# A change to a kernel

A Trainium2 kernel in raw Bass. Each change is traced through the code before it is run; then its result is given, and at the end why.

## The inputs

From the reference program:

~~~python
D_MODEL = 1024
BATCH = 1
SEQ = 256
DEPTH = 2
DEC_BATCH = 1
DEC_SEQ = 512
PAST_LEN = 128
PLE_DIM = 256
HG_WIDTH = D_MODEL // 2
HG_HEADS = 4
HG_DK = HG_WIDTH // HG_HEADS
HG_DV = HG_WIDTH // HG_HEADS
HG_CHUNK = 64
LB_FLOOR = 1e-30
DA_WIDTH = D_MODEL // 2
DA_HEADS = 4
DA_DV = DA_WIDTH // DA_HEADS
DA_DH = DA_DV // 2
Q_BLOCK = 128
D_FF = 2816
CONV_W = 3
ROPE_THETA = 10000.0
EPS = 1e-6
IN_COLS = 5 * HG_WIDTH + 3 * DA_WIDTH + 2 * D_MODEL
kernel_name = "hybrid_hgrn2_diffattn_encoder"
_drawn_inputs = setup_inputs
def setup_inputs(seed: int = 0) -> dict:
    key = jax.random.key(seed)
    ks = jax.random.split(key, 24)
    def nrm(k, shape, s):
        return s * jax.random.normal(k, shape, jnp.float32)
    def gain(k, shape):
        return 1.0 + 0.05 * jax.random.normal(k, shape, jnp.float32)
    return {
        "x_prompt": nrm(ks[0], (BATCH, SEQ, D_MODEL), 1.0),
        "x_sample": nrm(ks[1], (DEC_BATCH, DEC_SEQ, D_MODEL), 1.0),
        "p_prompt": nrm(ks[2], (DEPTH, BATCH, SEQ, PLE_DIM), 1.0),
        "p_sample": nrm(ks[3], (DEPTH, DEC_BATCH, DEC_SEQ, PLE_DIM), 1.0),
        "w_in": nrm(ks[4], (DEPTH, D_MODEL, IN_COLS), D_MODEL ** -0.5),
        "hgrn_lb_logits": nrm(ks[5], (DEPTH, 2, HG_WIDTH), 0.1),
        "hgrn_gnorm": gain(ks[6], (DEPTH, HG_DV)),
        "diff_lambda": nrm(ks[7], (DEPTH, 4, DA_DH), 0.1),
        "diff_subln": gain(ks[8], (DEPTH, DA_DV)),
        "w_branch_a": nrm(ks[9], (DEPTH, HG_WIDTH, D_MODEL), HG_WIDTH ** -0.5),
        "w_branch_b": nrm(ks[10], (DEPTH, DA_WIDTH, D_MODEL), DA_WIDTH ** -0.5),
        "w_out": nrm(ks[11], (DEPTH, D_MODEL, D_MODEL), D_MODEL ** -0.5),
        "norm_mix_pre": gain(ks[12], (DEPTH, D_MODEL)),
        "norm_mix_post": gain(ks[13], (DEPTH, D_MODEL)),
        "w_up": nrm(ks[14], (DEPTH, D_MODEL, 2 * D_FF), D_MODEL ** -0.5),
        "conv_w": nrm(ks[15], (DEPTH, CONV_W, 2 * D_FF), CONV_W ** -0.5),
        "conv_b": nrm(ks[16], (DEPTH, 2 * D_FF), 0.01),
        "w_down": nrm(ks[17], (DEPTH, D_FF, D_MODEL), D_FF ** -0.5),
        "norm_ffn_pre": gain(ks[18], (DEPTH, D_MODEL)),
        "norm_ffn_post": gain(ks[19], (DEPTH, D_MODEL)),
        "w_ple": nrm(ks[20], (DEPTH, PLE_DIM, D_MODEL), PLE_DIM ** -0.5),
        "w_ple_gate": nrm(ks[21], (DEPTH, D_MODEL, D_MODEL), D_MODEL ** -0.5),
        "norm_ple": gain(ks[22], (DEPTH, D_MODEL)),
    }
def setup_inputs(seed=0):
    import zlib
    import numpy as np
    out = dict(_drawn_inputs(seed))
    spreads = {}
    factors = {'hgrn_lb_logits': 21.666, 'conv_b': 5.339}
    for name, (base, spread) in spreads.items():
        noise = np.random.default_rng([zlib.crc32(name.encode()), seed]).standard_normal(out[name].shape)
        drawn = base * np.exp(spread * noise) if base else spread * noise
        out[name] = jnp.asarray(drawn.astype(out[name].dtype))
    for name, factor in factors.items():
        out[name] = (out[name] * factor).astype(out[name].dtype)
    return out
~~~

## The kernel

This version passes the check below. Parts that the changes do not touch are left out, as marked.

~~~python
import math
from contextlib import ExitStack
import concourse.bass as bass
from concourse import mybir
ALU = mybir.AluOpType
ACT = mybir.ActivationFunctionType
F32 = mybir.dt.float32
F32R = mybir.dt.float32r
U8 = mybir.dt.uint8
AX_X = mybir.AxisListType.X
P = 128
DEPTH = 2
TP, TS = 256, 512
T = TP + TS
NT = T // P
D = 1024
KD = D // P
HW = 512
NH = 4
DA_DH = 64
# ... lines 21 to 33 left out
ISLOTS = 2048
HP, QR = P // 2, P // 4
GROUPS = ((0, 1), (2, 4), (5, 6), (3, 7))
TOKEN_U = 3
ZROWS = 6
IN_UNITS = [(0, TOKEN_U), (0, 0), (0, 1), (0, 2)] + [(h, u) for h in range(1, NH) for u in range(4)] + [(None, u) for u in range(2 * NH)]
N_IN = len(IN_UNITS)
# ... lines 41 to 46 stand in the diff
U_WO = 28
U_UP = 32
U_DN = 54
N_DN = 42
U_PE = U_DN + N_DN
U_PG = U_PE + 2
N_UNITS = U_PG + 4
# ... lines 54 to 69 left out
    def __init__(self, sem, names, credit=0):
        self.sem, self.names, self.n, self.credit = sem, list(names), len(names), credit
# ... lines 72 to 166 left out
def build(nc, x_in, p_in, w_in, lb_logits, gnorm, lam_in, subln, w_a, w_b, w_out, n_mix_pre, n_mix_post,
          w_up, conv_p, w_down, n_ffn_pre, n_ffn_post, w_ple, w_ple_gate, n_ple, ident_in, masks_in,
          rope_in, out):
    with ExitStack() as ctx:
# ... lines 171 to 205 left out
        wrows, wr_off, _ = put("wrows", [P, 2, D], F32)
        rope = put("rope", [P, 2, T], F32, wr_off)[0]
        hn = keep("hn", [P, D])
        O2, o2_off, _ = put("O2", [P, NT, P], F32)
        gst = (hn, keep("gst1", [P, T]))
        hn2 = put("hn2", [P, D], F32, o2_off)[0]
        hw = (hn, hn2)
        raw = keep("raw", [P, 2, ISLOTS])
        whi = keep("whi", [P, 2, ISLOTS], F32R)
        wlo = keep("wlo", [P, 2, ISLOTS], F32R)
        X, x_off, _ = put("X", [P, NT, D], F32)
        lamb, lbs = X[:, 1, :], X[:, 2, 0:64]
        hT_hi, h_off, _ = put("hT_hi", [P, KD, T], F32R)
        hT_lo, _, h_end = put("hT_lo", [P, KD, T], F32R)
        m_off = place[0]
        prod, _, m_end = put("prod", [P, 2, 2, HF, TH], F32)
# ... lines 222 to 245 left out
        HN = put("HN", [P, KD, T], F32, m_off)[0]
# ... lines 247 to 253 left out
        mT_hi, mT_lo, GT, BT1, BT2 = stack(m_off, m_end, [
            ("mT_hi", [P, KD, T], F32R), ("mT_lo", [P, KD, T], F32R), ("GT", [P, 2, 2, T], F32),
            ("BT1", [P, T], F32), ("BT2", [P, T], F32)])
        Y0w = put("Y0w", [P, NT, 512], F32, m_off + 2 * KD * T * 4)[0]
        TMP = put("TMP", [P, D], F32, m_off + 2 * KD * T * 4 + NT * 512 * 4)[0]
# ... lines 259 to 264 left out
        TW, BW_ = (put(n, [P, HF, 512], F32, h_off + half * 2 * KD * TH * 4)[0] for n, half in (("TW", 1), ("BW", 0)))
        for half in range(2):
            hG.append(stack(h_off + half * 2 * KD * TH * 4, h_end, [(f"hG{half}_hi", [P, KD, TH], F32R), (f"hG{half}_lo", [P, KD, TH], F32R)]))
# ... lines 268 to 277 left out
        ps = ctx.enter_context(nc.psum_tensor("ps", [P, 8, 512], F32))
# ... lines 279 to 282 left out
        def sem(name):
            return ctx.enter_context(nc.semaphore(name))
        const_ld = sem("constants_loaded")
        id_ld = sem("identity_loaded")
        s_pre = sem("first_row_loaded")
        const_ok = sem("constants_ready")
        lam_exp = sem("lambda_exponentials")
        waited = sem("waited")
# ... lines 291 to 296 stand in the diff
        s_x = [sem(f"x_tiles_loaded_{n}") for n in range(3)]
        s_x0 = [sem(f"first_x_loaded_{t}") for t in range(NT)]
        s_xm = sem("x_loaded_for_ple")
        s_wr = sem("rows_loaded")
# ... lines 301 to 316 left out
        n1 = {e: steps(f"norm1_{e}", first_names(e)) for e in ("act", "dve", "pool", "pe")}
# ... lines 318 to 332 left out
        ab_act = steps("ab_act", [f"h{c}" for c in range(KD)])
        ab_dve = steps("ab_dve", [f"l{c}" for c in range(KD)])
# ... lines 335 to 405 left out
        def unit(L, j, i=None, each=2):
            n, half = L * N_UNITS + j, L * ((U_DN + N_UNITS - U_PG) // 2) + (j - (U_PG - U_DN if j >= U_PG else 0)) // 2
            turn = (j + L + (j >= U_PG)) % 2
            return (n, half, j % 2, turn) if i is None else (n + i * each, half + i * (each // 2), j % 2, turn)
# ... lines 410 to 413 left out
        def piece(r, nk=2):
            return view(raw[:], r % 4 * 1024, [[1, nk * 512]])
# ... lines 416 to 430 left out
        def raw_quarter(j, names):
            at = [(U_UP + j) % 2 * ISLOTS + RAW_AT[k] for k in names]
            return view(raw[:], at[0], [[at[-1] - at[0] or 512, len(at)], [1, 512]])
        def sum_operand(name, x, k):
            if name in SUM:
                return SUM[name][x][:, k, :]
            row, half = {"A11": (0, 0), "A12": (4, 0), "S3": (0, 1), "A22": (4, 1)}[name]
            return (hT_hi, hT_lo)[x][:, row + k, half * TH:(half + 1) * TH]
# ... lines 439 to 458 left out
            q, k0, nk = product(n)
            return prod[:, A_OF[q][0], A_OF[q][1], k0:k0 + nk, :]
        def up_out(j, gv, t0, tn):
# ... lines 462 to 467 stand in the diff
            return not gate_unit(j) and IN_UNITS[j][1] == TOKEN_U
        def stored(L, j):
            return entry(L, j) * 16 + 32
# ... lines 471 to 476 left out
        def _(sp):
# ... lines 478 to 480 left out
            sp.dma_start(ident[:], ident_in).then_inc(id_ld, 16)
# ... lines 482 to 484 left out
            for s in (w_lo, w_used):
# ... lines 486 to 488 left out
            def load(u, parts, width=ISLOTS):
                n, _, s, _ = u
                sp.wait_ge(w_lo, n + 1)
                sp.sem_inc(waited, 1)
                at = 0
                for src in parts:
                    cols = width // len(parts)
                    sp.dma_start(raw[:, s, at:at + cols].rearrange("p (k n) -> p k n", n=src.shape[-1]), src)\
                        .then_inc(w_loaded[s], 16 * 2 // len(parts))
                    at += cols
            for L in range(DEPTH):
                for j, (h, u) in enumerate(IN_UNITS):
                    if h is None:
                        load(unit(L, j), [rows(w_in, L, 0, KD, 8 * HW + u * 256, 256)])
                    else:
                        load(unit(L, j), [rows(w_in, L, 0, KD, h * P + g * HW, P) for g in GROUPS[u]])
# ... lines 505 to 516 left out
                for j in range(NFF):
                    load(unit(L, U_UP + j), [rows(w_up, L, 0, KD, j * P + half, P) for half in (0, FF)])
                for r in range(PIECES):
                    if r < 4:
                        sp.wait_ge(w_lo, unit(L, U_UP + NFF - 2 + r // 2)[0] + (1 + CREDIT))
                    elif STREAMED[r - 4] // 6 in SUM_W:
                        sp.wait_ge(dn_dve.sem, dn_dve.at(L, f"T_{STREAMED[r - 4]}"))
                    else:
                        sp.wait_ge(w_lo, unit(L, U_DN + STREAMED[r - 4])[0] + (1 + CREDIT))
# ... lines 526 to 531 left out
                sp.wait_ge(w_lo, unit(L, U_PE + 1)[0] + (1 + CREDIT))
                for c in range(2):
                    for u in range(2):
                        load(unit(L, U_PG + 2 * c + u), [rows(w_ple_gate, L, 4 * u, 4, c * 512, 512)])
# ... lines 536 to 544 stand in the diff
                n = len(chunks) * 3
                i = 0
                for w0, k in chunks:
                    if ready:
                        ready(k)
                    for a, b in PASSES:
                        for (t0, tn), bank in zip(HALVES, banks):
                            ins = mm(ps[:, bank, 0:tn], W[b][:, s, w0:w0 + P], rhs[a][:, k, t0:t0 + tn],
# ... lines 553 to 555 left out
            def token_chunks(lhs, s, chunks, first, last, counter, names, free, ready):
                for i, (w, k) in enumerate(chunks):
                    ready(k)
                    for t in range(NT):
                        if free and first and i == 0:
                            free(t)
                        for q, (a, b) in enumerate(PASSES):
                            end = last and i == len(chunks) - 1 and q == 2
                            ins = mm(ps[:, t, :], lhs[a][:, k, t * P:(t + 1) * P],
# ... lines 565 to 567 left out
                ins.then_inc(w_used, 1)
            def turn_sum(L, i):
# ... lines 570 to 573 left out
                elif i in (4, 5):
# ... lines 575 to 581 left out
            def quarter_product(L, j, name):
# ... lines 583 to 585 left out
                for k in range(4):
                    for i, (x, y) in enumerate(PASSES):
                        ins = mm(ps[:, 4 * (j % 2) + bank, 0:TH], quarter(L, W[y], j, (w,))[:, 0, k * P:(k + 1) * P], sum_operand(a, x, k),
# ... lines 589 to 591 left out
                else:
                    ins.then_inc(w_used, 1)
# ... lines 594 to 642 left out
            def norm_transposes(c, it, ahead=None, after=None, tiles=range(NT), buffers=(hn, hn)):
                for t in tiles:
                    if ahead and t == 0:
                        ahead(0)
                    if ahead and t + 1 < NT:
                        ahead(t + 1)
                    pe.wait_ge(c["dve"].sem, c["dve"].at(it, f"hn{t}"))
                    for h in range(2):
                        if t:
                            pe.wait_ge(c["dve"].sem, c["dve"].at(it, f"lo{t - 1}_{h}"))
                        for k in range(4):
                            ins = nc.tensor.transpose(ps[:, 6 + h, k * P:(k + 1) * P],
                                                      buffers[t % 2][:, (4 * h + k) * P:(4 * h + k + 1) * P], ident[:])
                        ins.then_inc(*c["pe"].step(f"tr{t}_{h}"))
                    if after and t:
                        after(t - 1)
                if after:
                    after(NT - 1)
# ... lines 661 to 704 left out
            def gla_far(it):
                pe.wait_ge(G_dve.sem, G_dve.at(it, "uq7"))
                for i, (s, t) in enumerate(FAR):
# ... lines 708 to 712 left out
                    ins = mm(ps[:, GB[i // 4 * 2], (i % 4) * P:(i % 4 + 2) * P], KS[:, d, s * P:(s + 1) * P],
# ... lines 714 to 716 left out
            def gla_out(it):
                pe.wait_ge(s_v, it * 16 + 16)
                pe.wait_ge(G_act.sem, G_act.at(it, "x8b"))
                for c in range(NT):
                    o = ps[:, GB[c // 4], (c % 4) * P:(c % 4 + 1) * P]
                    others = [(i, s) for i, (s, t) in enumerate(PAIRS) if t == c]
                    mm(o, AT[:, c, :], vN[:, c, :], start=True, stop=False)
                    for n, (i, s) in enumerate(others):
                        ins = mm(o, AX[:, i, :], vN[:, s, :], start=False, stop=(n == len(others) - 1))
                ins.then_inc(*G_pe.step("o"))
            def out_transposes(dve_steps, pe_steps, it, o, banks):
                for c in range(NT):
                    if c in (0, 4):
                        pe.wait_ge(dve_steps.sem, dve_steps.at(it, f"on{3 if c == 0 else 5}"))
                    ins = nc.tensor.transpose(ps[:, banks[c // 4], (c % 4) * P:(c % 4 + 1) * P], o[:, c, :], ident[:])
                    if c in (3, 5):
                        ins.then_inc(*pe_steps.step(f"tro{c // 4}"))
            def att_scores(it, q):
# ... lines 735 to 741 left out
                for m in range(2):
                    rows_ = slice(m * DA_DH, (m + 1) * DA_DH)
                    ins = mm(ps[:, AB[m], 0:kn], QK[rows_, 0, q * P:(q + 1) * P], QK[rows_, 1, k0:k0 + kn], start=True, stop=True)
                ins.then_inc(*A_pe.step(f"sc{q}"))
            def att_turn_weights(it, q):
# ... lines 747 to 749 left out
                elif it:
# ... lines 751 to 754 left out
            def att_values(it, q):
                k0, kn = SEQ_OF[q]
                pe.wait_ge(A_act.sem, A_act.at(it, f"at{q}"))
                if q == 0:
                    pe.wait_ge(s_vd, it * 16 + 16)
                for j in range(kn // P):
# ... lines 761 to 769 stand in the diff
                if t in (3, 5):
                    ins.then_inc(z_mid if t == 3 else w_used, 1)
            def project(w, q, token, banks, gate=False, second_bank=None):
                if q == 0:
                    unit_ready(w)
                b, half = divmod(q, 2)
                if token:
                    for t in ((0, 1), (2, 3), (4,), (5,))[q]:
                        token_tile(w, t, banks)
                    return
                def product(k, i, part):
                    (x, y), (t0, tn), bank = PASSES[i], HALVES[part], banks[b][part]
                    w0 = k * 256 + b * P if gate else b * 1024 + k * P
                    return mm(ps[:, bank, 0:tn], W[y][:, w[3], w0:w0 + P],
                              hT[x][:, k, t0:t0 + tn], start=(k == 0 and i == 0), stop=(k == KD - 1 and i == 2))
                k0 = 4 * half
# ... lines 786 to 793 left out
                for k in range(k0, 4 * half + 4):
# ... lines 795 to 797 left out
                if half:
                    ins.then_inc(z_mid if b == 0 else w_used, 1)
                elif gate and b and w[0] % N_UNITS == N_IN - 1:
                    ins.then_inc(z_last, 1)
            def mixers(L, h):
                it = L * NH + h
                following = h + 1 < NH
                def side(s):
                    for j, q in side_quarters(h, s):
# ... lines 807 to 809 left out
                        elif q == 0 and token_unit(j - 1):
                            pe.wait_ge(z_out, e)
                        elif q % 2 == 0:
# ... lines 813 to 840 left out
                out_transposes(G_out, G_tro, it, O1, (AB[2], GB[0]))
                if following:
                    att_scores(it + 1, 0)
# ... lines 844 to 857 stand in the diff
                        norm_transposes(n1, L, tiles=(t + 2,), buffers=hw)
                if L:
                    pe.wait_ge(pg_act.sem, pg_act.at(L - 1, f"s1_{NT - 1}"))
# ... lines 861 to 868 left out
                for i in range(2):
                    it = L * 2 + i
                    for u in range(2):
                        w = unit(L, U_BR + u, i)
                        unit_ready(w)
                        for b in range(2):
# ... lines 875 to 878 left out
                            ins.then_inc(*(br_pe.step(f"blk{u}") if b == 0 else (w_used, 1)))
                def m_ready(k):
                    pe.wait_ge(br_dve.sem, br_dve.at(L * 2 + k // 4, f"ml{k % 4 // 2}_{k % 2}"))
                for u in range(2):
                    w = unit(L, U_WO + u)
                    unit_ready(w)
                    token_chunks(mT, w[3], [(k, 4 * u + k) for k in range(4)], u == 0, u == 1, wo_pe, [f"a0_{t}" for t in range(NT - 1)],
                                 lambda t: pe.wait_ge(br_dve.sem, br_dve.at(L * 2 + 1, f"tb11_{t // 4}")), m_ready)
                def wo_part(u, t):
# ... lines 888 to 890 left out
                    if t == 0:
                        unit_ready(w)
                    for k in range(4):
                        for q, (a, b) in enumerate(PASSES):
                            ins = mm(ps[:, t, :], mT[a][:, 4 * u + k, t * P:(t + 1) * P], W[b][:, w[3], k * 512:(k + 1) * 512],
                                     start=(u == 0 and k == 0 and q == 0), stop=(u == 1 and k == 3 and q == 2))
                    if t == NT - 1:
                        ins.then_inc(w_used, 1)
                    elif u:
# ... lines 900 to 908 left out
                def up_part(j, b, th):
# ... lines 910 to 918 left out
                    if th:
                        ins.then_inc(*(up_pe.step(f"blk{j}") if b == 0 else (w_used, 1)))
# ... lines 921 to 939 left out
                ins.then_inc(w_used, 1)
# ... lines 941 to 974 left out
                for n in range(N_DN - 2):
# ... lines 976 to 985 left out
                    ins.then_inc(w_used, 1)
# ... lines 987 to 990 left out
                for t in range(HT):
                    for n, nk in ((N_DN - 2, 2), (N_DN - 1, 1)):
# ... lines 993 to 996 left out
                        if t == HT - 1:
                            ins.then_inc(w_used, 1)
# ... lines 999 to 1011 left out
                def e_tile(i):
# ... lines 1013 to 1017 left out
                    if t == 0:
                        unit_ready(unit(L, U_PE + c))
                    for k in range(2):
                        for x, (a, b) in enumerate(PASSES):
                            ins = mm(ps[:, HT + i % HT, :], PT[a][:, k, t * P:(t + 1) * P], ple_ring(L, W[b], c)[:, k * 512:(k + 1) * 512],
                                     start=(k == 0 and x == 0), stop=(k == 1 and x == 2))
                    ins.then_inc(*(pe_pe.step(f"e{i}") if i < 2 * NT - 2 else (w_used, 1)))
                def gate_part(c, u, t):
                    w = unit(L, U_PG + 2 * c + u)
                    if u == 0:
                        if c:
                            pe.wait_ge(pg_act.sem, pg_act.at(L, f"s0_{t}"))
                        elif t < HT:
# ... lines 1031 to 1035 left out
                    if t == 0:
                        unit_ready(w)
                    for k in range(4):
                        for q, (a, b) in enumerate(PASSES):
                            ins = mm(ps[:, t, :], gate_tokens(a, 4 * u + k, t), W[b][:, w[3], k * 512:(k + 1) * 512],
                                     start=(u == 0 and k == 0 and q == 0), stop=(u == 1 and k == 3 and q == 2))
                    if t == NT - 1:
                        ins.then_inc(w_used, 1)
                    elif u:
# ... lines 1045 to 1049 left out
                for c, u, t in ((0, 0, 0), (0, 0, 1), (None, None, 3), (0, 0, 2), (0, 1, 0), (None, None, 4), (0, 1, 1), (0, 1, 2),
# ... lines 1051 to 1054 left out
                    if c is None and u:
                        norm_transposes(n1, L + 1, tiles=(t,), buffers=hw)
                    elif c is None:
# ... lines 1058 to 1062 left out
        def _(dve):
            v = nc.vector
            count = [0]
            def link(ins, name=None):
                count[0] += 1
                ins.then_inc(const_ok, 1)
                dve.wait_ge(const_ok, count[0])
                if name:
# ... lines 1071 to 1076 stand in the diff
                link(v.tensor_copy(masks[:].rearrange("p a j -> p (a j)"), X[:, 0, 0:NL * P]))
                link(v.tensor_tensor(view(lamb, 512, [[128, 2], [64, 2], [1, 64]]), view(lamb, 0, [[256, 2], [128, 2], [1, 64]]),
                                     view(lamb, 64, [[256, 2], [128, 2], [1, 64]]), ALU.mult))
# ... lines 1080 to 1082 left out
                link(v.tensor_tensor(view(lbs, 8, [[2, 8], [1, 2]]), view(lbl[:], 0, [[2, 8], [1, 2]]),
                                     view(lbs, 0, [[1, 8], [0, 2]]), ALU.subtract), "exponents")
# ... lines 1085 to 1092 left out
                link(v.tensor_tensor(lbs[:, 56:64], lbs[:, 40:48], p0, ALU.subtract))
                link(v.tensor_tensor(lbs[:, 48:56], p0, p0, ALU.subtract))
                for l in range(DEPTH):
# ... lines 1096 to 1099 left out
                    link(v.tensor_tensor(lams[:, 8 + l:9 + l], lams[:, 5 + 2 * l:6 + 2 * l], lams[:, 4 + 2 * l:5 + 2 * l], ALU.subtract))
                    link(v.tensor_scalar(laytab[:, 2 * l:2 * l + 1], lams[:, 8 + l:9 + l], -lambda_init(l), None, ALU.add))
                    link(v.memset(laytab[:, 2 * l + 1:2 * l + 2], 1.0 - lambda_init(l)), "all")
            def low(u):
                n, _, s, g = u
# ... lines 1105 to 1110 stand in the diff
                        done(c["act"], it, f"hi{h}_{k}")
                        v.tensor_tensor(hT_lo[:, 4 * k:4 * k + 4, h * P:(h + 1) * P],
                                        ps[:, turn_bank(h, k), :].rearrange("p (k t) -> p k t", k=4),
                                        hT_hi[:, 4 * k:4 * k + 4, h * P:(h + 1) * P].bitcast(F32), ALU.subtract)\
                            .then_inc(*c["dve"].step(f"lo{h}_{k}"))
                for s in range(NT + 2):
# ... lines 1117 to 1130 left out
                    if 0 <= n < NT:
                        done(c["pool"], it, f"rs{n}")
                        v.scalar_tensor_tensor(hn_tile(n), x[:, n, :].rearrange("p (k c) -> p k c", k=KD), rsx[:, n:n + 1],
                                               wrows[:, 0, :].rearrange("p (k c) -> p k c", k=KD), ALU.mult, ALU.mult)\
# ... lines 1135 to 1139 left out
            def first_scaled(L, n):
                if n == 0:
                    dve.wait_ge(s_pre, L * 16 + 16)
                done(n1["pool"], L, f"rs{n}")
                v.scalar_tensor_tensor(hw[n % 2][:], XM[:, n, :], rsx[:, n:n + 1], wrows[:, 0, :], ALU.mult, ALU.mult)\
                    .then_inc(*n1["dve"].step(f"hn{n}"))
            def first_low(L, h):
                for k in range(2):
                    done(n1["act"], L, f"hi{h}_{k}")
                    v.tensor_tensor(hT_lo[:, 4 * k:4 * k + 4, h * P:(h + 1) * P], ps[:, 6 + k, :].rearrange("p (k t) -> p k t", k=4),
                                    hT_hi[:, 4 * k:4 * k + 4, h * P:(h + 1) * P].bitcast(F32), ALU.subtract)\
                        .then_inc(*n1["dve"].step(f"lo{h}_{k}"))
# ... lines 1152 to 1233 left out
            def mixers(L, h):
                it = L * NH + h
                following = h + 1 < NH
                def side(s):
                    for j in side_splits(h, s):
                        low(unit(L, j))
# ... lines 1240 to 1285 left out
            for L in range(DEPTH):
                if L == 0:
                    for i in range(NT + 1):
                        if i < NT:
                            first_scaled(L, i)
# ... lines 1291 to 1297 stand in the diff
                v.tensor_copy(lay_now[:], laytab[:, bass.ds(L * 2, 2)]).then_inc(*lay_dve.step("lay"))
                done(lay_dve, L, "lay")
                v.tensor_scalar(sl_row[:], sl_row[:], lay_now[:, 1:2], None, ALU.mult).then_inc(*lay_dve.step("slw"))
                for u in range(2, DENSE):
                    low(unit(L, u))
# ... lines 1303 to 1305 left out
                low(unit(L, DENSE))
                for h in range(NH):
                    mixers(L, h)
                for c in range(KD):
                    done(ab_act, L, f"h{c}")
                    v.tensor_tensor(hT_lo[:, c, :], abT[:, c, :], hT_hi[:, c, :].bitcast(F32), ALU.subtract).then_inc(*ab_dve.step(f"l{c}"))
                for i in range(2):
                    it = L * 2 + i
                    for u in range(2):
                        low(unit(L, U_BR + u + 1, i))
                        for b in range(2):
# ... lines 1317 to 1319 left out
                            else:
                                dve.wait_ge(w_used, unit(L, U_BR + u, i)[0] + 3)
# ... lines 1322 to 1334 left out
                            v.tensor_tensor(mT_lo[:, bass.ds(blk, 1), :].rearrange("p o t -> p (o t)"), BT1[:],
                                            mT_hi[:, bass.ds(blk, 1), :].rearrange("p o t -> p (o t)").bitcast(F32), ALU.subtract)\
                                .then_inc(*br_dve.step(f"ml{n}"))
                low(unit(L, U_WO + 1))
                low(unit(L, U_WO + 2))
# ... lines 1340 to 1342 left out
                low(unit(L, U_WO + 3))
# ... lines 1344 to 1347 left out
                norm_stage(nr, L, X, Y0w, lambda t: None, lambda s: low(unit(L, U_UP + (s == 5))) if s in (3, 5) else None)
                def low_dn(n):
                    dve.wait_ge(w_hi, unit(L, U_DN + n)[0] + 1)
                    v.tensor_tensor(ring(L, wlo, n), w_source(n), ring(L, whi, n).bitcast(F32), ALU.subtract).then_inc(w_lo, 1)
# ... lines 1352 to 1367 left out
                def sum_w(n):
# ... lines 1369 to 1373 left out
                    else:
# ... lines 1375 to 1378 left out
                        if q == 4:
                            done(dn_dve, L, f"T_{n - 12}")
                            dve.wait_ge(w_lo, unit(L, U_DN + n - 6)[0] + (1 + CREDIT))
                        if q == 6:
                            done(dn_dve, L, f"T_{n - 12}")
                            dve.wait_ge(w_lo, unit(L, U_DN + n - 24)[0] + (1 + CREDIT))
                        out_, x, y = {2: (tw, piece(r, nk), bw), 4: (bw, tw, piece(r, nk)), 6: (tw, piece(r, nk), tw)}[q]
                    v.tensor_tensor(out_, x, y, ALU.subtract).then_inc(*dn_dve.step(f"T_{n}"))
# ... lines 1387 to 1421 left out
                def sum_low(i):
                    name, t = TURNED[i]
                    done(row_act, L, f"{name}_{t}")
                    v.tensor_tensor(sum_home(name, 1, t), ps[:, TURN_BANK[i], :].rearrange("p (k t) -> p k t", k=4),
                                    sum_home(name, 0, t).bitcast(F32), ALU.subtract).then_inc(*row_lo.step(f"{name}_{t}"))
                def weight_sum(j, name):
                    n, half, s, _ = unit(L, U_UP + j)
                    if name == "T1":
                        dve.wait_ge(w_loaded[s], half * 32 + 32)
# ... lines 1431 to 1439 left out
                def quarter_low(j, *names):
                    part = "".join(names)
                    if part == "T3N4":
                        dve.wait_ge(w_hi, unit(L, U_UP + j)[0] + 1)
                    else:
                        done(q_hi, L, f"{part}{j}")
                    v.tensor_tensor(quarter(L, wlo, j, names), raw_quarter(j, names), quarter(L, whi, j, names).bitcast(F32), ALU.subtract)\
                        .then_inc(*((w_lo, 1) if part == "T3N4" else q_lo.step(f"{part}{j}")))
# ... lines 1448 to 1529 left out
                def residual(s):
# ... lines 1531 to 1544 left out
                    if h >= 0:
                        hi, lo = hG[h // HT]
                        cols = slice(h % HT * P, (h % HT + 1) * P)
                        for k in range(2):
                            done(f2["act"], L, f"hi{h}_{k}")
                            v.tensor_tensor(lo[:, 4 * k:4 * k + 4, cols], ps[:, 6 + k, :].rearrange("p (k t) -> p k t", k=4),
                                            hi[:, 4 * k:4 * k + 4, cols].bitcast(F32), ALU.subtract).then_inc(*f2["dve"].step(f"lo{h}_{k}"))
# ... lines 1552 to 1554 left out
                for n in range(N_DN):
# ... lines 1556 to 1565 left out
                    for q, k, t in copies_dve(n):
                        if t < HT - 1:
                            done(dn_pe, L, f"q{q}_{t}")
                        else:
                            dve.wait_ge(w_used, unit(L, U_DN + 6 * q + 5)[0] + (1 + CREDIT))
# ... lines 1571 to 1580 left out
                    if n in (38, 39):
                        dve.wait_ge(w_hi, unit(L, U_PE + n - 38)[0] + 1)
                        v.tensor_tensor(ple_ring(L, wlo, n - 38), piece(len(STREAMED) + n - 38), ple_ring(L, whi, n - 38).bitcast(F32), ALU.subtract)\
                            .then_inc(w_lo, 1)
                    if n in (36, 39):
                        for b in ((0, 1) if n == 36 else (2,)):
                            done(pt_act, L, f"h{b}")
                            v.tensor_tensor(view(PT_lo[:], b * 512, [[1, 512]]), ps[:, 6 + b % 2, :],
                                            view(PT_hi[:], b * 512, [[1, 512]]).bitcast(F32), ALU.subtract).then_inc(*pt_dve.step(f"l{b}"))
# ... lines 1590 to 1708 left out
        def _(act):
            a = nc.scalar.activation
            def done(c, it, name):
                act.wait_ge(c.sem, c.at(it, name))
            def high(u, free=None):
                n, half, s, g = u
# ... lines 1715 to 1720 stand in the diff
                def split(h):
                    for k in range(2):
                        done(c["pe"], it, f"tr{h}_{k}")
                        a(hT_hi[:, 4 * k:4 * k + 4, h * P:(h + 1) * P], ps[:, turn_bank(h, k), :].rearrange("p (k t) -> p k t", k=4), ACT.Copy)\
                            .then_inc(*c["act"].step(f"hi{h}_{k}"))
                for s in range(NT + 2):
# ... lines 1727 to 1734 left out
                    if 0 <= n < NT:
# ... lines 1736 to 1741 left out
                        a(junk(n), x[:, n, :].rearrange("p (k c) -> p k c", k=KD), ACT.Square, accum_out=ssx[:, n:n + 1]).then_inc(*c["act"].step(f"sqx{n}"))
# ... lines 1743 to 1767 left out
            def merge_keys(it, l):
# ... lines 1769 to 1773 left out
                a(KM[l % 2][:], view(KS[:], 0, [[2 * h, T // (2 * h)], [T + h, 2], [1, h]]), ACT.Copy).then_inc(*G_act.step(f"km{l}"))
            def gla_diagonal(it):
# ... lines 1776 to 1778 left out
                a(AT[:], view(ps[:], GB[1] * 512 + 256, [[P, NT], [1, P]]), ACT.Copy).then_inc(*G_act.step("dg"))
# ... lines 1780 to 1789 left out
            def copy_out(L, j, b, banks):
# ... lines 1791 to 1801 left out
                for bank, c0, cn in places:
                    a(gst[b][:, at:at + cn], ps[:, bank, c0:c0 + cn], ACT.Copy).then_inc(z_out, 1)
                    at += cn
            def store_out(L, j, b):
                h, u = IN_UNITS[j]
                act.wait_ge(z_out, entry(L, j) * 4 + (2 * b + 2))
                if token_unit(j):
                    act.dma_start(zN[4 * b * P:(6 if b else 4) * P, h * 2 * P:(h + 1) * 2 * P].rearrange("(t p) c -> p t c", p=P),
                                  gst[b][:, 0:512 if b else 1024].rearrange("p (t c) -> p t c", c=2 * P)).then_inc(z_st[b], 16)
                else:
                    row0 = ((ZROWS * NH + 2 * u + b) if h is None else (h * ZROWS + 2 * u + b)) * P
                    act.dma_start(zT[row0:row0 + P, :], gst[b][:, 0:T]).then_inc(z_st[b], 16)
# ... lines 1814 to 1826 left out
            def load_qk(L, h):
# ... lines 1828 to 1834 left out
                half = DA_DH // 2
                for n in range(4):
                    act.dma_start(QKs[n * half:(n + 1) * half], src[(n ^ 1) * half:((n ^ 1) + 1) * half]).then_inc(s_qk, 16)
# ... lines 1838 to 1850 left out
            def heads_high(L, c):
# ... lines 1852 to 1855 left out
                a(hT_hi[:, c, :], abT[:, c, :], ACT.Copy).then_inc(*ab_act.step(f"h{c}"))
            def mixers(L, h):
# ... lines 1858 to 1872 left out
                for k in range(NL):
# ... lines 1874 to 1884 left out
                    if k < NT:
# ... lines 1886 to 1889 left out
                        a(At[:, k % 2, 0:kn], ps[:, AB[2], 0:kn], ACT.Copy).then_inc(*A_act.step(f"at{k}"))
# ... lines 1891 to 1904 left out
                a(AX[:, 0:4, :], ps[:, GB[2], :].rearrange("p (i t) -> p i t", t=P), ACT.Copy).then_inc(*G_act.step("x7s"))
                done(G_pe, it, "lv7p")
                a(AX[:, 4:6, :], ps[:, GB[1], 256:512].rearrange("p (i t) -> p i t", t=P), ACT.Copy).then_inc(*G_act.step("x7p"))
# ... lines 1908 to 1910 left out
                for k, b in enumerate("fb"):
                    done(G_pe, it, f"lv8{b}")
                    a(AX[:, 6 + 4 * k:10 + 4 * k, :], ps[:, GB[2 * k], :].rearrange("p (i t) -> p i t", t=P), ACT.Copy).then_inc(*G_act.step(f"x8{b}"))
                side_store(TAIL + 1)
                for k, n in ((0, 4), (1, 2)):
                    done(A_pe, it, f"tro{k}")
                    a((ab2 if following else abT[:, 2 * NH - 1, :])[:, 4 * k * P:(4 * k + n) * P], ps[:, AB[k], 0:n * P], ACT.Copy).then_inc(*A_act.step(f"ab{k}"))
# ... lines 1918 to 1959 left out
                else:
                    act.wait_ge(s_ab, L * 32 + 32)
                    act.wait_ge(z_last, L + 1)
                    for c in range(KD // 2):
# ... lines 1964 to 1966 left out
            def first_squares(L, n):
# ... lines 1968 to 1971 left out
                if n > 1:
                    done(n1["pe"], L, f"tr{n - 2}_1")
                a(hw[n % 2][:], XM[:, n, :], ACT.Square, accum_out=ssx[:, n:n + 1]).then_inc(*n1["act"].step(f"sqx{n}"))
            def first_high(L, h):
                for k in range(2):
                    done(n1["pe"], L, f"tr{h}_{k}")
                    a(hT_hi[:, 4 * k:4 * k + 4, h * P:(h + 1) * P], ps[:, 6 + k, :].rearrange("p (k t) -> p k t", k=4), ACT.Copy)\
                        .then_inc(*n1["act"].step(f"hi{h}_{k}"))
# ... lines 1980 to 1985 left out
            for L in range(DEPTH):
                if L == 0:
                    for i in range(NT + 1):
                        if i < NT:
                            first_squares(L, i)
# ... lines 1991 to 1997 stand in the diff
                    a(lbs[:, 24:40], lbs[:, 8:24], ACT.Exp).then_inc(lam_exp, 1)
                done(n1["dve"], L, f"hn{NT - 1}")
                act.dma_start(rope[:], rope_in.rearrange("p (a t) -> p a t", a=2)).then_inc(s_wr, 16)
# ... lines 2001 to 2003 left out
                for u in range(DENSE):
                    if u:
                        high(unit(L, u + 1))
# ... lines 2007 to 2022 left out
                for c in range(KD // 2, KD):
# ... lines 2024 to 2027 left out
                for i in range(2):
                    it = L * 2 + i
                    for u in range(2):
# ... lines 2031 to 2034 left out
                        high(unit(L, U_BR + u + 1, i))
                        for b in range(2):
# ... lines 2037 to 2039 left out
                            a(mT_hi[:, bass.ds(i * 4 + (2 * u + b), 1), :].rearrange("p o t -> p (o t)"), BT1[:], ACT.Copy)\
                                .then_inc(*br_act.step(f"mh{u}_{b}"))
                done(ab_dve, L, f"l{KD - 1}")
                act.wait_ge(s_out, L * 192 + 16)
                load_x(X, L)
                high(unit(L, U_WO + 1))
                high(unit(L, U_WO + 2))
# ... lines 2047 to 2075 left out
                def high_dn(n):
# ... lines 2077 to 2086 left out
                    a(ring(L, whi, n), w_source(n), ACT.Copy).then_inc(w_hi, 1)
                def prod_high(n):
# ... lines 2089 to 2107 left out
                    a(ph_slot(0, n), a_source(n), ACT.Copy).then_inc(*dn_act.step(f"ph{n}"))
# ... lines 2109 to 2139 left out
                def sum_high(i):
# ... lines 2141 to 2144 left out
                    a(sum_home(name, 0, t), ps[:, TURN_BANK[i], :].rearrange("p (k t) -> p k t", k=4), ACT.Copy).then_inc(*row_act.step(f"{name}_{t}"))
                def quarter_high(j, *names):
                    part = "".join(names)
                    _, half, s, _ = unit(L, U_UP + j)
                    if names[0] in ("B11", "B22"):
                        act.wait_ge(w_loaded[s], half * 32 + 32)
# ... lines 2151 to 2163 left out
                    a(quarter(L, whi, j, names), raw_quarter(j, names), ACT.Copy)\
                        .then_inc(*((w_hi, 1) if part == "T3N4" else q_hi.step(f"{part}{j}")))
                def quarter_copy(j, name):
# ... lines 2167 to 2176 left out
                    a(dst, ps[:, bank + (2 if name == "p5" else 0), 0:TH], ACT.Copy).then_inc(*q_act.step(f"{name}_{j}"))
# ... lines 2178 to 2243 left out
                def residual(s, between=None):
# ... lines 2245 to 2255 left out
                    if h >= 0:
                        if h in (0, HT):
                            act.wait_ge(w_lo, unit(L, U_DN + (29 if h == 0 else N_DN - 1))[0] + (1 + CREDIT))
                        for k in range(2):
                            done(f2["pe"], L, f"tr{h}_{k}")
                            a(hG[h // HT][0][:, 4 * k:4 * k + 4, h % HT * P:(h % HT + 1) * P],
                              ps[:, 6 + k, :].rearrange("p (k t) -> p k t", k=4), ACT.Copy).then_inc(*f2["act"].step(f"hi{h}_{k}"))
# ... lines 2263 to 2269 left out
                def turned(b):
# ... lines 2271 to 2273 left out
                    a(view(PT_hi[:], b * 512, [[1, 512]]), ps[:, 6 + b % 2, :], ACT.Copy).then_inc(*pt_act.step(f"h{b}"))
                squared = None
                for n in range(N_DN):
# ... lines 2277 to 2293 left out
                    for q, k, t in copies_act(n):
                        if q is not None:
# ... lines 2296 to 2299 left out
                            a({"s1": Y11, "s5": Y22, "s2": Y12}[k][:, t, :], ps[:, FIRST_BANK[q] + t, :], ACT.Copy).then_inc(*dn_act.step(f"{k}_{t}"))
# ... lines 2301 to 2324 left out
                    if n in (38, 39):
# ... lines 2326 to 2328 left out
                        a(ple_ring(L, whi, n - 38), piece(r), ACT.Copy).then_inc(w_hi, 1)
# ... lines 2330 to 2332 left out
                def e_out(i):
# ... lines 2334 to 2338 left out
                    a(E[c][:, t, :], ps[:, HT + i % HT, :], ACT.Copy).then_inc(*pe_act.step(f"e{i}"))
# ... lines 2340 to 2441 left out
~~~

## The check

Each version is built for the chip and then run in the instruction-level simulator with its race detector on. The run must end, and the outputs must be finite and agree with the reference within bounds. A version can fail by a data race, a semaphore race, a deadlock, NaN or inf, wrong values, a read of memory that it has not written, or a refusal by the build. The simulator fills memory that was never written with NaN and refuses most reads of bytes that still belong to an earlier tile.

## Change 1, to the kernel above

~~~diff
--- before.py
+++ after.py
@@ -41,6 +41,7 @@
 DENSE = 6
 SIDE = ((6, 10), (10, 14), (14, 18), (18, 24))
 PRE, TAIL = 0, 1 + NL
+WARM = (32, 8)
 SLOTS = ((2, 1, 1, 1, 1, 1, 1, 1, 1, 2, 2, 1, 1), (0, 1, 1, 1, 1, 1, 1, 1, 1, 2, 2, 2, 2),
          (0, 1, 1, 1, 1, 1, 1, 1, 1, 2, 2, 2, 2), (0, 2, 2, 2, 2, 2, 2, 2, 2, 2, 2, 2, 2))
 U_BR = 24
@@ -291,6 +292,9 @@
         w_loaded = [sem("unit_loaded_slot0"), sem("unit_loaded_slot1")]
         w_hi = sem("unit_high_part")
         w_lo = sem("unit_low_part")
+        warm_ok = sem("warm_operand_written")
+        half_hi = sem("first_unit_first_half_high")
+        half_lo = sem("first_unit_first_half_low")
         w_used = sem("unit_used")
         dn_ld = [sem(f"down_piece_loaded_{i}") for i in range(4)]
         bw_ld = [sem(f"down_quarters_loaded_{i}") for i in range(3)]
@@ -462,6 +466,8 @@
             return view(ps[:], (4 * (j % 2) + 2 * gv) * 512 + TO + t0, [[1, tn]]) if j < N0 else U[:, j % 2, gv, t0:t0 + tn]
         def gate_tokens(a, k, t):
             return hG[t // HT][a][:, k, t % HT * P:(t % HT + 1) * P]
+        def unit_half(t, s, i):
+            return t[:, s, :].rearrange("p (b k) -> p b k", b=2)[:, :, i * 512:(i + 1) * 512]
         def gate_unit(j):
             return IN_UNITS[j][0] is None
         def token_unit(j):
@@ -536,9 +542,14 @@
         @block.tensor
         def _(pe):
             mm = nc.tensor.matmul
-            pe.wait_ge(id_ld, 16)
             PASSES = ((0, 0), (0, 1), (1, 0))
             hT, mT, PH, PT, W = (hT_hi, hT_lo), (mT_hi, mT_lo), (PH_hi, PH_lo), (PT_hi, PT_lo), (whi, wlo)
+            def keep_warm(n):
+                for _ in range(n):
+                    mm(ps[:, 0, 0:P], gst[1][:, 4 * P:5 * P], gst[1][:, 4 * P:5 * P], start=True, stop=True)
+            pe.wait_ge(warm_ok, 1)
+            keep_warm(WARM[0])
+            pe.wait_ge(id_ld, 16)
             def unit_ready(u):
                 pe.wait_ge(w_lo, u[0] + (1 + CREDIT))
             def feature_block(rhs, s, chunks, banks, ready=None):
@@ -761,9 +772,11 @@
                     ins = mm(ps[:, AB[2], 0:P], At[:, q % 2, j * P:(j + 1) * P], vD[:, k0 // P + j, :],
                              start=(j == 0), stop=(j == kn // P - 1))
                 ins.then_inc(*A_pe.step(f"av{q}"))
-            def token_tile(w, t, banks):
+            def token_tile(w, t, banks, second_half=None):
                 o = ps[:, (banks[0][0], banks[0][1], banks[1][0])[t // 2], (t % 2) * 256:(t % 2 + 1) * 256]
                 for k in range(KD):
+                    if second_half and k == KD // 2:
+                        second_half()
                     for i, (x, y) in enumerate(PASSES):
                         ins = mm(o, hT[x][:, k, t * P:(t + 1) * P], view(W[y][:], w[3] * ISLOTS + k * P, [[1024, 2], [1, P]]),
                                  start=(k == 0 and i == 0), stop=(k == KD - 1 and i == 2))
@@ -844,14 +857,19 @@
                 side(TAIL + 4)
             for L in range(DEPTH):
                 def first_tile(t):
-                    if t == 0:
+                    halves = L == 0 and t == 0
+                    if halves:
+                        pe.wait_ge(half_lo, 1)
+                    elif t == 0:
                         unit_ready(unit(L, 0))
                     if L:
                         pe.wait_ge(pg_act.sem, pg_act.at(L - 1, f"s1_{t // 2}"))
                     pe.wait_ge(n1["dve"].sem, n1["dve"].at(L, f"lo{t}_1"))
-                    token_tile(unit(L, 0), t, ((0, 1), (2, 3)))
+                    token_tile(unit(L, 0), t, ((0, 1), (2, 3)), (lambda: unit_ready(unit(L, 0))) if halves else None)
                 if L == 0:
-                    norm_transposes(n1, L, tiles=(0, 1), buffers=hw)
+                    norm_transposes(n1, L, tiles=(0,), buffers=hw)
+                    keep_warm(WARM[1])
+                    norm_transposes(n1, L, tiles=(1,), buffers=hw)
                 for t in range(NT):
                     first_tile(t)
                     if t + 2 < NT:
@@ -1071,6 +1089,7 @@
                     mark[name] = count[0]
             def done(c, it, name):
                 dve.wait_ge(c.sem, c.at(it, name))
+            v.memset(gst[1][:, 4 * P:5 * P], 1.0).then_inc(warm_ok, 1)
             link(v.memset(half_neg[:], -0.5))
             def constants():
                 dve.wait_ge(const_ld, 48)
@@ -1105,6 +1124,12 @@
                 dve.wait_ge(w_hi, n + 1)
                 v.tensor_tensor(wlo[:, g, :], raw[:, s, :], whi[:, g, :].bitcast(F32), ALU.subtract)\
                     .then_inc(w_lo, 1)
+            def low_halves(u):
+                n, _, s, g = u
+                dve.wait_ge(half_hi, 1)
+                v.tensor_tensor(unit_half(wlo, g, 0), unit_half(raw, s, 0), unit_half(whi, g, 0).bitcast(F32), ALU.subtract).then_inc(half_lo, 1)
+                dve.wait_ge(w_hi, n + 1)
+                v.tensor_tensor(unit_half(wlo, g, 1), unit_half(raw, s, 1), unit_half(whi, g, 1).bitcast(F32), ALU.subtract).then_inc(w_lo, 1)
             def norm_stage(c, it, x, residual=None, bank_ready=None, extra=None):
                 def split(h):
                     for k in range(2):
@@ -1291,7 +1316,7 @@
                         if i:
                             first_low(L, i - 1)
                         if i == 1:
-                            low(unit(L, 0))
+                            low_halves(unit(L, 0))
                     low(unit(L, 1))
                     constants()
                 dve.wait_ge(s_lay, L * 48 + 48)
@@ -1715,6 +1740,12 @@
                 act.wait_ge(w_loaded[s], half * 32 + 32)
                 act.wait_ge(w_used, free[0] + (1 + CREDIT) if free else n + 1)
                 a(whi[:, g, :], raw[:, s, :], ACT.Copy).then_inc(w_hi, 1)
+            def high_halves(u):
+                n, half, s, g = u
+                act.wait_ge(w_loaded[s], half * 32 + 32)
+                act.wait_ge(w_used, n + 1)
+                a(unit_half(whi, g, 0), unit_half(raw, s, 0), ACT.Copy).then_inc(half_hi, 1)
+                a(unit_half(whi, g, 1), unit_half(raw, s, 1), ACT.Copy).then_inc(w_hi, 1)
             def used(u):
                 act.wait_ge(w_used, u[0] + (1 + CREDIT))
             def norm_stage(c, it, x, junk, residual=None, extra=None, x_ready=None):
@@ -1991,7 +2022,7 @@
                         if i:
                             first_high(L, i - 1)
                         if i == 1:
-                            high(unit(L, 0))
+                            high_halves(unit(L, 0))
                     high(unit(L, 1))
                     act.wait_ge(const_ok, mark["exponents"])
                     a(lams[:, 4:8], lams[:, 0:4], ACT.Exp).then_inc(lam_exp, 1)
~~~

### Trace

1. Hunks in order.
 - `WARM = (32, 8)`: two trip counts.
 - Three new semaphores: `warm_ok`, `half_hi`, `half_lo`.
 - `unit_half`: a view of one slot of `raw`, `whi` or `wlo`.
 - PE start: `keep_warm` multiplies `gst[1][:, 4P:5P]` by itself into PSUM bank 0, columns 0:128. It waits `warm_ok`, runs 32 matmuls, and the `id_ld` wait now follows.
 - `token_tile`: optional callback at k=4.
 - `first_tile`: at L=0, t=0 it waits `half_lo` and passes `unit_ready` as the callback. The transposes of tiles 0 and 1 become two calls with 8 warm matmuls between.
 - DVE: a memset of the `gst[1]` slice increments `warm_ok`; `low_halves` replaces `low` for unit 0.
 - ACT: `high_halves` replaces `high` for unit 0.

2. Legality and bounds of the warm operand. `gst = (hn, keep("gst1", [P, T]))` with T=768, so columns 512:640 are in bounds. Both operands are the same 128x128 SBUF slice, and the output is 128 columns of one bank, within the 512-column limit. `start=True, stop=True` makes each matmul its own group. The memset writes 1.0 into all the bytes read and `pe.wait_ge(warm_ok, 1)` precedes the first read, so every product is 128, finite. The default type of `keep` is in a line left out; the names `hn` and `gst1` share it, and `hn` goes through `nc.tensor.transpose` as a PE operand with `ident`.

3. Does `gst1` share bytes with something written in the prologue? `O2` is [P, 6, 128], 3072 bytes per partition. `hn2` is put at `o2_off` with [P, 1024], 4096 bytes, so it runs 1024 bytes past `O2`. `gst1` is kept right after `O2`, so if `keep` follows on, `hn2` covers `gst1` columns 0:256. ACT writes `hw[1] = hn2` in `first_squares(0, 1)`, and that has no order with the warm matmuls. A slice at columns 0:128 would have raced. The slice chosen is bytes 2048 to 2560 of `gst1`, beyond the 1024 overlapped bytes. The overlap is real but does not reach the operand. The body of `keep` is left out, yet no printed `put` at an explicit offset names that region otherwise.

4. Later writers of the same slice. `copy_out` on ACT writes `gst[b][:, at:at + cn]` in the mixer input units. A token unit stores columns 0:512 for b=1; a feature unit stores 0:768, which includes 512:640. Those copies read product banks of PE matmuls issued after all 40 warm matmuls, and `project` and `token_tile` signal them with `z_mid` or `w_used`. The waits inside `copy_out` are left out. The Trainium skill, on TensorE, states that matmuls start and complete in program order, so a later PE increment covers the warm reads. The DVE memset comes before those through `warm_ok`. Ordered.

5. PSUM bank 0. Who else touches it between the start and `first_tile(0)`? The transposes go to `ps[:, 6 + h, ...]`, and `first_high` and `first_low` read `ps[:, 6 + k, :]`: banks 6 and 7. At t=0, `token_tile` takes `banks[0][0]` = 0, columns 0:256, and its first matmul has `start=(k == 0 and i == 0)`. That clears the bank's written-bits and overwrites, so the value 128 is not accumulated into the result. The 8 later warm matmuls fall between tile 0's and tile 1's transposes, before `first_tile(0)`, so no open group in bank 0 can lose its bits. ACT or DVE reads bank 0 only after `z_mid`, later still. No collision.

6. Are the halves cut where the product consumes them? Unit 0 is (0, 3), `GROUPS[3]` = (3, 7): two parts of 1024 columns, each eight chunks of 128. `unit_half` with b=2 gives [P, 2, 1024]; half 0 is columns 0:512 and 1024:1536, half 1 is 512:1024 and 1536:2048. The product reads `w[3] * ISLOTS + k * P, [[1024, 2], [1, P]]`. For k=0 that is 0:128 and 1024:1152; for k=3, 384:512 and 1408:1536, both in half 0. For k=4 it is 512:640 and 1536:1664, the start of half 1; k=7 ends at 1024 and 2048. `if second_half and k == KD // 2` fires at k=4 before that matmul. The union covers all 2048 columns.

7. Slots and semaphore values. `unit(0, 0)`: n=0, half=0, s=0, turn=0. `high_halves` waits `w_loaded[0]` at 32, both parts, and `w_used` at 1, the same thresholds as `high`. `half_hi` is incremented once, waited at 1 once; likewise `half_lo` and `warm_ok`. `w_hi` and `w_lo` each still rise by one for the unit, so every later threshold is unchanged. At L=1, `halves` is False and `unit_ready` runs.

8. Does PE see `whi` half 0 at `half_lo`? ACT writes it and increments `half_hi`; DVE waits `half_hi`, reads it and writes `wlo` half 0, then increments `half_lo`. Both writes precede PE's first read. For half 1: `w_hi`, then `w_lo`, then the callback's `unit_ready`. Closed on both operands.

9. Can SP overwrite `raw` slot 0 while half 0 is read? The next load of slot 0 is unit 2, which waits `w_lo` at 3; the initial credit makes that the completion of unit 0's or a later low part (the value of CREDIT is left out, the threshold unchanged). The increment sits on the second DVE instruction only. Does it cover the first one's read? The Trainium skill describes the VectorE queue as strict FIFO, with the next instruction held until the pipe empties; here a wait on `w_hi` also stands between. The first instruction's reads end before the second completes. ACT's half 0 read is covered by `half_hi`, which DVE waited for. No race follows. The two DVE instructions, and the two ACT ones, touch disjoint columns, so no same-engine dependency needs a further wait.

10. Deadlock. PE's first wait is `warm_ok`, met by the first DVE instruction, which waits for nothing. The split transposes keep the order `tr0_0, tr0_1, tr1_0, tr1_1`, and the `lo0_h` waits are met by `first_low(0, 0)`, which precedes `low_halves` in DVE's i=1 trip. ACT runs `first_high(0, 0)`, then `high_halves`, which depends on loads and credit only. PE reaches `half_lo` after tile 1's transposes, whose `hn1` comes from `first_scaled(0, 1)`, earlier in the same trip. No cycle.

11. `id_ld` still precedes the first transpose. `const_ok` counts are untouched, because the memset does not pass through `link`. The bitcast views keep a 4-byte type and 3-D shapes with equal dims [P, 2, 512], all starting at partition 0, so VectorE's different-quadrant hazard is absent. Three semaphores join a total whose count is left out; the core has 256, of which some are reserved.

12. Weighing. No fault was found on any path. The riskiest new access is the PE read of `gst[1][:, 4 * P:5 * P]` beside the unordered writes of `hn2`; the sizes in `hn2 = put("hn2", [P, D], F32, o2_off)` end the overlap at column 256. The second riskiest, the half split, closes at `k == KD // 2`. The forecast is that the version passes.

Verdict before the run: it passes the check (chance of passing: 92 in 100).

### Result

The version passed the check. It also gave the right result on a Trainium2 chip.

## Why change 1 passed

A near version read memory that it had not written, or went out of bounds:

~~~text
RuntimeError: Attempt to read data for sbuf tensor gst1_77 (id: 34) accessed memory that's potentially conflicting with
  - hn2_78 (line 180, 
~~~

From that version to this one:

~~~diff
--- before.py
+++ after.py
@@ -547,5 +547,5 @@
             def keep_warm(n):
                 for _ in range(n):
-                    mm(ps[:, 0, 0:P], gst[1][:, 0:P], gst[1][:, 0:P], start=True, stop=True)
+                    mm(ps[:, 0, 0:P], gst[1][:, 4 * P:5 * P], gst[1][:, 4 * P:5 * P], start=True, stop=True)
             pe.wait_ge(warm_ok, 1)
             keep_warm(WARM[0])
@@ -1090,5 +1090,5 @@
             def done(c, it, name):
                 dve.wait_ge(c.sem, c.at(it, name))
-            v.memset(gst[1][:, 0:P], 1.0).then_inc(warm_ok, 1)
+            v.memset(gst[1][:, 4 * P:5 * P], 1.0).then_inc(warm_ok, 1)
             link(v.memset(half_neg[:], -0.5))
             def constants():
~~~

The easiest place to break was the warm operand. `hn2` is put at `o2_off` as [P, D], 4096 bytes per partition, while `O2` there holds NT * P * 4 = 3072. The excess of 1024 bytes is 256 fp32 columns. `gst1` is kept next after `O2`; the body of `keep` is left out, but the message names `gst1_77` and `hn2_78` as conflicting, which confirms the overlap.

The near version wrote and multiplied `gst[1][:, 0:P]`, inside those 256 columns. `first_squares` writes `hw[1]`, which is `hn2`, with no printed wait on the warm matmuls, so a warm read can find `hn2`'s bytes. The message names the pair of tensors, not the instructions. The deciding rule is the stated check: most reads of bytes that still belong to another tensor are refused.

The present line, `gst[1][:, 4 * P:5 * P]`, covers columns 512 to 639, clear of the overlap, and `v.memset(gst[1][:, 4 * P:5 * P], 1.0).then_inc(warm_ok, 1)` writes exactly what is read. Bank 0 is safe because `token_tile` opens with `start=(k == 0 and i == 0)`. The half split holds because chunks 0 to 3 of both parts lie in half 0, and `unit_ready` runs before chunk 4.

The trace in hindsight. Step 3 decided it: the overlap of 256 columns and the slice at 512 recount correctly, and the near run bears out its warning about columns 0:128, though that run reported a conflicting read rather than a race.

Step 9 is partly false: "held until the pipe empties". The Trainium skill, on VectorE, holds an instruction only when its start quadrants differ from the earlier ones or a pointer scalar forces it; an instruction not held starts earlier. The strict FIFO queue still stands. The `w_hi` wait orders ACT with DVE, not DVE with itself.

Steps 3, 4 and 9 leaned on left-out lines: `keep`, the waits in `copy_out`, and CREDIT. The result settles these for the simulator, and the correct chip run agrees.

To carry over. When a change borrows an existing buffer as scratch early in a kernel, add up the bytes of every tensor placed at an explicit offset just before it, and check that the borrowed columns lie past the end of any that outgrows its host and may be written while the scratch is in use.
